# A change to a kernel

A Trainium2 kernel in raw Bass. Each change is traced through the code before it is run; then its result is given, and at the end why.

## The inputs

From the reference program:

~~~python
D_MODEL = 1024
BATCH = 1
SEQ = 512
DEPTH = 2
HEAD_DIM = 64
N_HEADS = 16
D_MIX = N_HEADS * HEAD_DIM
N_HEADS_A = 8
N_KV_A = 2
WINDOW = 128
N_HEADS_B = 4
MOBA_BLOCK = 256
MOBA_TOPK = 3
N_HEADS_C = 4
C_KV_LATENT = 128
N_IDX_HEADS = 4
IDX_DIM = 64
DSA_TOPK = 256
D_FF = 2816
N_BUCKETS = 32
MAX_DISTANCE = 128
RMS_EPS = 1e-6
Q_BLOCK = 128
A_Q = N_HEADS_A * HEAD_DIM
A_KV = N_KV_A * HEAD_DIM
B_QKV = N_HEADS_B * HEAD_DIM
C_Q = N_HEADS_C * HEAD_DIM
C_QIDX = N_IDX_HEADS * IDX_DIM
COL_SIZES = (A_Q, A_KV, A_KV, B_QKV, B_QKV, B_QKV, C_Q, C_KV_LATENT, C_QIDX, IDX_DIM, N_IDX_HEADS)
D_IN = A_Q + 2 * A_KV + 3 * B_QKV + C_Q + C_KV_LATENT + C_QIDX + IDX_DIM + N_IDX_HEADS
N_A_LAYERS = DEPTH // 2
N_B_LAYERS = DEPTH - N_A_LAYERS
A_HEADS = 8
A_HEAD_DIM = D_MODEL // A_HEADS // 2
B_HEADS = 16
B_HEAD_DIM = D_MODEL // B_HEADS
CONV_WIDTH = 3
SUBLN_EPS = 1e-5
NEG_INF = -1e30
_drawn_inputs = setup_inputs
def setup_inputs(seed=0):
    out = dict(first_inputs(seed))
    for name, value in second_inputs(seed + 1).items():
        if name != "x":
            out[name + "_2"] = value
    return out
def setup_inputs(seed=0):
    import zlib
    import numpy as np
    out = dict(_drawn_inputs(seed))
    spreads = {}
    factors = {'a_lam_q1_2': 3.794, 'a_lam_k1_2': 3.22, 'b_f_2': 25.896, 'b_norm_pre_2': 6.304}
    for name, (base, spread) in spreads.items():
        noise = np.random.default_rng([zlib.crc32(name.encode()), seed]).standard_normal(out[name].shape)
        drawn = base * np.exp(spread * noise) if base else spread * noise
        out[name] = __import__('jax').numpy.asarray(drawn.astype(out[name].dtype))
    for name, factor in factors.items():
        out[name] = (out[name] * factor).astype(out[name].dtype)
    return out
~~~

## The kernel

This version passes the check below. Parts that the changes do not touch are left out, as marked.

~~~python
import math
from contextlib import ExitStack
import numpy as np
import concourse.bass as bass
from concourse import mybir
T, D, F, P = 512, 1024, 2816, 128
DEPTH, HD = 2, 64
KT, NT = D // P, T // P
FB = F // P
HALVES = 2
FH = FB // HALVES
BUCKETS, MAX_DIST, WINDOW = 32, 128, 128
D_IN, D_KVF = 2244, 2064
HA, HB, HC, HI = 8, 4, 4, 4
# ... lines 15 to 19 left out
NEAR = 2 * P
SPAN = T + P
PACK = P * NT * (NT + 1) // 2
LAMBDA_INIT = 0.8 - 0.6 * math.exp(0.0)
QA, KA, VA, QB, KB, VB, QC, CKV, QI, KI = 0, 4, 5, 6, 8, 10, 12, 14, 15, 17
W_IN_ORDER = [KI, QI, QI + 1, CKV] + list(range(CKV))
KI_COLS = D_IN - KI * P
FG_ROW, FG_COLS = 96, 112
# ... lines 28 to 36 left out
TURN_AT = {0: 0, 1: 0, 3: T - P, 2: 0}
SLOT_AT = {0: 0, 1: T, 3: 2 * T - P, 2: 2 * T}
# ... lines 39 to 48 left out
def program(nc, A, out, stages):
# ... lines 50 to 64 left out
    MIX = {n: i for i, n in enumerate(n for n in stages if n[:3] == "mix")}
# ... lines 66 to 98 left out
    T_FIRST = {n: KT * i for i, n in enumerate(n for n in stages if n in CHAINED)}
    USED = {n: (KT - 1) * i for i, n in enumerate(n for n in [m for m in stages if m[:4] == "ffn2"] + ["fox_q"])}
# ... lines 101 to 106 left out
    PL_FIRST = {n: 16 * i for i, n in enumerate(n for n in stages if n[:3] in ("mix", "fox"))}
    FF = {n: FB * i for i, n in enumerate(n for n in stages if n[:3] in ("ffn", "con"))}
    CV = {n: FB * i for i, n in enumerate(n for n in stages if n[:4] == "conv")}
    ctx = ExitStack()
    with ctx:
        where = [nc.sbuf_base + (-nc.sbuf_base) % 32]
        def room(size):
            at = where[0]
            where[0] += size + (-size) % 32
            assert where[0] <= nc.sbuf_usable_end, where[0]
            return at
        def put(name, shape, at=None, dt=f32):
            size = 4 * int(np.prod(shape[1:]))
            return nc.alloc_sbuf_tensor_at(name, shape, dt, offset=room(size) if at is None else at)
        def sem(name):
            return ctx.enter_context(nc.semaphore(name))
        xres = put("xres", [P, KT, T])
        h_hi, h_lo = (put(n, [P, KT, T], dt=f32r) for n in ("h_hi", "h_lo"))
        raw = [put(f"w_raw{i}", [P, FH, P]) for i in range(2)]
        w_hi = [put(f"w_hi{i}", [P, FH, P], dt=f32r) for i in range(2)]
        w_lo = [put(f"w_lo{i}", [P, FH, P], dt=f32r) for i in range(2)]
        bias_at = room(4 * (HA * NEAR + (HB + HC) * T))
        bias_win = put("bias_win", [P, HA, NEAR], bias_at)
# ... lines 130 to 137 stand in the diff
        proj = put("proj", [P, 24, T], big_at)
        pen_bias = [put(f"pen_bias{i}", [P, PACK], big_at + 4 * (18 * T + i * PACK)) for i in range(2)]
        val_at = room(4 * 8 * T)
        v_win = put("v_win", [P, NT, P], val_at)
        v_blk = put("v_blk", [P, NT, 2 * P], val_at + 4 * T)
        v_sp = put("v_sp", [P, NT, HD], val_at + 4 * 3 * T)
        k_swap = put("k_swap", [P, T], val_at + 4 * 4 * T)
        k_idx = put("k_idx", [P, T], val_at + 4 * 6 * T)
        k_sp = put("k_sp", [P, T], val_at + 4 * 7 * T)
        v_all = put("v_all", [P, NT, D], val_at)
        acc = put("acc", [P, KT, T], val_at)
        xtok = put("xtok", [P, NT, D], val_at)
        prob_at = room(2 * 4 * PACK)
        score_at = room(4 * PACK)
        pair = [put("probs0", [P, PACK], prob_at), put("probs1", [P, PACK], prob_at + 4 * PACK)]
        third = put("probs2", [P, PACK], score_at)
        in_proj = put("probs2_mix", [P, PACK], big_at + 4 * CKV * T)
        PROBS = {"mix": pair + [in_proj], "fox": pair + [third],
                 "diff": pair + [third, put("probs3", [P, PACK], bias_at)]}
        rel = put("rel", [P, HI, T], prob_at)
        score = put("score", [P, PACK], score_at)
        ckv_n = put("ckv_n", [P, T], prob_at + 4 * HI * T)
        gated = put("gated", [P, T], prob_at)
        gate_r = put("gate_r", [P, T], prob_at + 8 * T)
        tap_g = put("tap_g", [P, T], prob_at + 4 * T)
        tap_v = put("tap_v", [P, T], prob_at + 8 * T)
        prod = put("prod", [P, T], prob_at + 12 * T)
        scaled_g, scaled_v = put("scaled_g", [P, T], prob_at + 16 * T), put("scaled_v", [P, T], score_at)
        norm_t = [put(f"norm_t{i}", [P, T], prob_at + 4 * i * T) for i in range(4)]
        biased_at = room(4 * PACK)
        biased = put("biased", [P, PACK], biased_at)
# ... lines 169 to 174 stand in the diff
        v_sp_t = put("v_sp_t", [P, T], big_at + 4 * 23 * T)
        ssq, rms, rstd = put("ssq", [P, T]), put("rms", [P, T]), put("rstd", [P, T])
        ident, ones = put("ident", [P, P]), put("ones", [P, P])
        gain_rows, gains = put("gain_rows", [P, P], turned_at), put("gains", [P, P])
        conv_rows = [put(f"conv_rows{i}", [4 * FB, P], turned_at + 4 * P * (1 + i)) for i in range(4)]
        conv = put("conv", [P, DEPTH, 4, 2 * FB])
        onehot = [put(f"onehot{i}", [BUCKETS + 1, SPAN], bias_at + 4 * SPAN * i) for i in range(2)]
        table, table2 = put("table", [BUCKETS + 1, 16]), put("table2", [BUCKETS + 1, 8])
        brow = [put(f"brow{i}", [16, SPAN], bias_at + 4 * SPAN * (2 + i)) for i in range(3)]
        w_kvup = put("w_kvup", [P, DEPTH, P])
        few_rows = put("few_rows", [DEPTH + 1, P], turned_at + 4 * P * 8)
        g_few = put("g_few", [P, DEPTH + 1])
        g_ckv, g_sub = g_few[:, 0:DEPTH], g_few[:, DEPTH:DEPTH + 1]
        sinks, nsinks = put("sinks", [P, DEPTH, HA]), put("nsinks", [P, DEPTH, HA])
        lam_in, lam_t = put("lam_in", [P, 4, HD], turned_at + 4 * P * 5), put("lam_t", [P, 2, HD], turned_at + 4 * P * 7)
        lam_e = put("lam_e", [P, 2])
        nlam = put("nlam", [P, 1])
        spare = put("spare", [P, 1])
        eps_c, sub_eps, mean_p = put("eps_c", [P, 1]), put("sub_eps", [P, 1]), put("mean_p", [P, P])
        nmax, psum_r, recip = (put(n, [P, 4, NT]) for n in ("nmax", "psum_r", "recip"))
# ... lines 195 to 199 left out
        bank = [ctx.enter_context(nc.psum_tensor(f"bank{i}", [P, T], f32)) for i in range(8)]
# ... lines 201 to 203 left out
        STATB, OUT = bank[2], bank[7]
        SCORES = [bank[0], bank[1], bank[3], bank[4]]
        DOTS = [bank[3], bank[4], bank[5], bank[6]]
        TURN = [bank[5], bank[6], bank[2]]
# ... lines 208 to 237 left out
        lam_ready, fg_one, fg_ready, decay_in = sem("lam_ready"), sem("fg_one"), sem("fg_ready"), sem("decay_in")
# ... lines 239 to 267 left out
        def keys(job, i):
            first = P * max(0, i - 1) if job["window"] else 0
            return first, P * (i + 1) - first
# ... lines 271 to 284 left out
        gain_at, at = {}, 0
        for g in GAINS:
            for l in range(GAIN_ROWS.get(g, 1)):
                gain_at[g, l] = at
                at += KT
# ... lines 290 to 305 left out
        CONV_FF = {n: sum(FB for m in stages[:i] if kind(m) == "conv") for i, n in enumerate(stages)}
# ... lines 307 to 315 left out
        def _(sp):
# ... lines 317 to 325 left out
            def ff(name, up_a, up_b, down):
                for hf in range(HALVES):
                    c = BASE[name] + 30 * hf
                    first = hf * FH * P
                    with sp.Fori(1 if c == 0 else 0, FH) as j:
                        for s, w in enumerate((up_a, up_b)):
                            load(c + s, w[:, :, DS(first + P * j, P)], j)
# ... lines 333 to 343 left out
            for n, g in enumerate(GAINS):
# ... lines 345 to 363 left out
            sp.dma_start(bf_col[FG_ROW:FG_ROW + 16, :],
                          A["b_f_2"].rearrange("(h a) -> h a", a=1)).then_inc(small_in, 16)
            for n, w in enumerate(("a_lam_q1_2", "a_lam_k1_2", "a_lam_q2_2", "a_lam_k2_2")):
                sp.dma_start(lam_in[:, n, :],
                              A[w].rearrange("l d -> (l d)").partition_broadcast(P)).then_inc(small_in, 16)
            for name in stages:
# ... lines 370 to 374 left out
                elif kind(name) == "mix":
                    w = kview(A["w_in"], l)
                    for i, cb in enumerate(W_IN_ORDER[:4]):
# ... lines 378 to 397 left out
        def _(pool):
            steps = [0]
            def chain(ins):
                steps[0] += 1
                ins.then_inc(pool_step, 1)
                pool.wait_ge(pool_step, steps[0])
            chain(nc.gpsimd.memset(ident[:, :], 0.0))
            chain(nc.gpsimd.affine_select(out=ident[:, :], in_=ident[:, :], compare_op=ALU.not_equal, fill=1.0,
                                          base=0, pattern=[[-1, P]], channel_multiplier=1))
            chain(nc.gpsimd.memset(ones[:, :], 1.0))
            chain(nc.gpsimd.memset(table[BUCKETS:BUCKETS + 1, :], 1.0))
            chain(nc.gpsimd.memset(table2[BUCKETS:BUCKETS + 1, :], 1.0))
            chain(nc.gpsimd.memset(eps_c[:, :], RMS_EPS))
            chain(nc.gpsimd.memset(sub_eps[:, :], SUBLN_EPS))
            nc.gpsimd.memset(mean_p[:, :], 1.0 / P).then_inc(consts, 1)
            def sum_squares(wait_block, src, n=KT):
                for k in range(n):
                    wait_block(k)
                    if k == 0:
                        chain(nc.gpsimd.tensor_tensor(ssq[:, :], src[:, k, :], src[:, k, :], ALU.mult))
                        continue
                    chain(nc.gpsimd.tensor_tensor(psq[:, :], src[:, k, :], src[:, k, :], ALU.mult))
                    add = nc.gpsimd.tensor_tensor(ssq[:, :], ssq[:, :], psq[:, :], ALU.add)
                    if k < n - 1:
                        chain(add)
                    else:
                        add.then_inc(ssq_ready, 1)
            def store_bias_rows():
                for r, (_, _, heads) in enumerate(TABLES):
# ... lines 427 to 432 left out
            def normalise(stage, v):
# ... lines 434 to 438 left out
                for i in range(NT // 2):
                    tile = buf[:, off(i):off(i) + keys(job, i)[1]]
                    ins = nc.gpsimd.tensor_scalar(tile, tile, recip[:, g % 4, i:i + 1], None, ALU.mult)
# ... lines 442 to 453 left out
            for name in stages:
# ... lines 455 to 460 left out
                        spread_bias(bias_far[:, :, :], 1, T)
                    for i in range(1, NT):
                        pool.wait_ge(score_ready, 3 * MIX[name] + i)
                        own = score[:, off(i) + P * i:off(i + 1)]
                        nc.gpsimd.affine_select(out=own, in_=own, compare_op=ALU.is_ge, fill=MASKED, base=0,
                                                pattern=[[-1, P]], channel_multiplier=1).then_inc(score_masked, 1)
                    for v in range(N_HEADS[name]):
                        normalise(name, v)
                        if v in (9, 10, 12, 13):
                            select((9, 10, 12, 13).index(v))
                if name == "diff":
                    pool.wait_ge(tab_dram, 16 * len(TABLES))
                    if MIX:
                        pool.wait_ge(s_biased, NT * JOB[name])
                    spread_bias(bias_diff[:, :, :], 2, T)
                    for v in range(KT):
                        normalise(name, v)
                if name == "fox":
                    pool.wait_ge(o_ready, OUTB["fox"])
                    chain(nc.gpsimd.memset(causal[:, :], 0.0))
# ... lines 481 to 495 stand in the diff
                    sum_squares(lambda k: wait_evacuated(pool, out_units[name] + k), acc, KT - 1)
                    for k in range(KT):
                        pool.wait_ge(t_ready, T_FIRST[name] + k + 1)
                        nc.gpsimd.tensor_tensor(xres[:, k, :], xres[:, k, :], norm_t[k % 4][:, :], ALU.add).then_inc(x_done, 1)
                before = name
        @block.scalar
        def _(act):
            def hi(c, j=0, also=None):
                if c >= len(UNIT):
                    return
                nk, cols = UNIT[c]
                if also is not None:
                    act.wait_ge(*also)
                if c >= 2:
                    act.wait_ge(mm_done, c - 1 + 2 * j)
                act.wait_ge(raw_full[c % 2], 16 * (c // 2 + 1) + 16 * j)
                nc.scalar.activation(w_hi[c % 2][:, 0:nk, 0:cols], raw[c % 2][:, 0:nk, 0:cols],
                                     ACT.Copy).then_inc(hi_ready, 1)
            def root(name, n):
                nc.scalar.activation(spare[:, :], eps_c[:, :], ACT.Sqrt)
# ... lines 516 to 549 left out
            def gated_ff(name):
                for hf in range(HALVES):
                    c = BASE[name] + 30 * hf
                    def pair(j):
                        at, jj = (c + 2 * j, 0) if isinstance(j, int) else (c + 2, j - 1)
# ... lines 555 to 557 left out
                        if at in FIRST:
                            act.wait_ge(*product)
                        else:
                            hi(at + 2, jj)
                            hi(at + 3, jj, also=product)
# ... lines 563 to 569 left out
            def conv_ff(name):
# ... lines 571 to 574 left out
                for hf in range(HALVES):
                    c = BASE[name] + 30 * hf
                    cv = CV[name] + FH * hf
                    def pair(j, first=False):
                        at, jj = (c + 2 * j, 0) if isinstance(j, int) else (c + 2, j - 1)
                        if not first:
# ... lines 581 to 583 left out
                        early = first and hf == 0
                        if early:
                            act.wait_ge(*made_g)
                        else:
                            hi(at + 2, jj, also=made_g)
                        if not first:
# ... lines 590 to 593 left out
                        else:
                            hi(at + 3, jj, also=made_v)
# ... lines 596 to 598 left out
                    pair(0, first=True)
# ... lines 600 to 605 left out
            def turn_values(stage, groups):
                for g, dst in enumerate(groups):
# ... lines 608 to 626 left out
            def probs_out(stage, v):
                g = HEAD[stage] + v
                for n, group in enumerate(TURN_GROUPS):
# ... lines 630 to 691 left out
            def channel_rows():
# ... lines 693 to 698 left out
                for r, (_, _, heads) in enumerate(TABLES):
# ... lines 700 to 705 left out
            for name in stages:
# ... lines 707 to 722 left out
                elif kind(name) == "mix":
                    l = MIX[name]
                    for i, cb in enumerate(W_IN_ORDER):
# ... lines 726 to 743 left out
                                ins = nc.scalar.activation(rel[:, h, 0:w], DOTS[h][:, 0:w], ACT.Relu, scale=SCALE)
                            ins.then_inc(rel_ready, 1)
                        if i == 8:
                            root("ckv_" + name, P)
                        if i == 14:
                            act.wait_ge(kvup_done, l + 1)
                            nc.scalar.activation(k_sp[0:HD, :], OUT[0:HD, :], ACT.Copy)
                            nc.scalar.activation(k_sp[HD:P, :], OUT[0:HD, :], ACT.Copy)
                            nc.scalar.activation(v_sp_t[HD:P, :], OUT[HD:P, :], ACT.Copy).then_inc(kv_ready, 1)
                    turn_values(name, [v_win[:, :, :], v_blk[:, :, 0:P], v_blk[:, :, P:2 * P], v_sp[:, :, :]])
                    attention(name)
                    down_parts(c + 18, name)
                elif kind(name) == "diff":
                    for i in range(2, 3 * KT):
                        hi(c + i + 2)
                    turn_values(name, [v_all[:, :, P * g:P * (g + 1)] for g in range(KT)])
                    attention(name)
                    down_parts(c + 3 * KT, None)
                elif kind(name) == "fox":
                    z, e, u, cq, ck = (t[FG_ROW:FG_ROW + 16, :] for t in fgate)
# ... lines 764 to 770 stand in the diff
                            act.wait_ge(fg_act, 1)
                            nc.scalar.activation(e, z, ACT.Abs).then_inc(fg_act, 1)
                            act.wait_ge(fg_act, 2)
                            nc.scalar.activation(e, e, ACT.Exp, scale=-1.0).then_inc(fg_act, 1)
                            act.wait_ge(fg_one, 1)
                            nc.scalar.activation(cq, u, ACT.Ln).then_inc(fg_act, 1)
                        if i == 2 * KT - 1:
                            for k in range(KT):
                                h_high("fox_q", k)
                    turn_values(name, [v_all[:, :, P * g:P * (g + 1)] for g in range(KT)])
                    attention(name)
                    down_parts(c + 1 + 3 * KT, None)
                elif kind(name) == "conv":
                    conv_ff(name)
                if name in CHAINED:
                    wait_evacuated(act, out_units[name] + KT - 1)
                    nc.scalar.activation(sq[1][:, :], acc[:, KT - 1, :], ACT.Square).then_inc(sq_ready, 1)
                    root("post_" + name, D)
            for t in range(NT):
                for a in range(2):
                    act.wait_ge(y_turned, 2 * t + a + 1)
                    nc.scalar.activation(xtok[:, t, T * a:T * (a + 1)], bank[3 + 2 * (t % 2) + a][:, :],
                                         ACT.Copy).then_inc(y_out, 1)
        @block.vector
        def _(dve):
            steps = [0]
            def mark(ins):
# ... lines 798 to 800 left out
            def chain(ins):
                dve.wait_ge(dve_step, mark(ins))
            def lo(c, j=0):
# ... lines 804 to 807 left out
                nc.vector.tensor_tensor(w_lo[c % 2][:, 0:nk, 0:cols], raw[c % 2][:, 0:nk, 0:cols],
                                        w_hi[c % 2][:, 0:nk, 0:cols].bitcast(f32), ALU.subtract).then_inc(lo_ready, 1)
# ... lines 810 to 814 left out
            def h_low(name, k):
                g, l = PRE_GAIN[name]
                dve.wait_ge(hhi_ready, KT * PRE[name] + k + 1)
                nc.vector.scalar_tensor_tensor(h_lo[:, k, :], xres[:, k, :], gain(g, l, k), h_hi[:, k, :].bitcast(f32),
                                               ALU.mult, ALU.subtract).then_inc(h_ready, 1)
            def post(name):
# ... lines 821 to 823 left out
                for k in range(KT + lag):
                    if k < KT:
                        if k >= 4:
                            dve.wait_ge(x_done, X_FIRST[name] + k - 3)
                        nc.vector.scalar_tensor_tensor(norm_t[k % 4][:, :], acc[:, k, :], gain(g, l, k), rstd2[:, :],
                                                       ALU.mult, ALU.mult).then_inc(t_ready, 1)
                    if k >= lag and name in NEXT:
                        h_low(NEXT[name], k - lag)
            def divided(c, dst, j=0, rows=slice(0, P)):
                dve.wait_ge(mm_done, c + 1 + 2 * j)
                nc.vector.tensor_tensor(dst, result(c)[rows, :], rstd[rows, :], ALU.mult).then_inc(bank_free[c % 2], 1)
            def act_low(count, jj):
                dve.wait_ge(acthi_ready, count)
                nc.vector.tensor_tensor(act_lo[:, DS(jj, 1), :], prod[:, :].rearrange("p (o n) -> p o n", o=1),
                                        act_hi[:, DS(jj, 1), :].bitcast(f32), ALU.subtract).then_inc(act_ready, 1)
            def output_gemm(c, how, name):
                def take(c, n, j=0):
# ... lines 841 to 843 left out
                    if how == "half":
                        ins = nc.vector.scalar_tensor_tensor(xres[:, DS(n, 1), :], got, 0.5, xres[:, DS(n, 1), :],
                                                             ALU.mult, ALU.add)
                    elif how == "add":
                        ins = nc.vector.tensor_tensor(xres[:, DS(n, 1), :], got, xres[:, DS(n, 1), :], ALU.add)
                    elif how == "set":
                        ins = nc.vector.tensor_scalar(acc[:, DS(n, 1), :], got, 1.0, None, ALU.mult)
                    else:
                        ins = nc.vector.tensor_tensor(acc[:, DS(n, 1), :], got, acc[:, DS(n, 1), :], ALU.add)
# ... lines 853 to 867 left out
            def gated_ff(name):
                for hf in range(HALVES):
                    c = BASE[name] + 30 * hf
                    a0 = FF[name] + FH * hf
                    def pair(j):
                        at, jj = (c + 2 * j, 0) if isinstance(j, int) else (c + 2, j - 1)
                        divided(at, scaled_g[:, :], jj)
                        if at not in FIRST:
                            lo(at + 2, jj)
                        dve.wait_ge(silu_ready, a0 - CONV_FF[name] + 1 + j)
                        nc.vector.tensor_tensor(gate_r[:, :], gated[:, :], rstd[:, :], ALU.mult).then_inc(gate_ready, 1)
                        dve.wait_ge(gate_ready, a0 - CONV_FF[name] + 1 + j)
                        dve.wait_ge(mm_done, c + 2 + 2 * j)
                        nc.vector.tensor_tensor(prod[:, :], gate_r[:, :], result(at + 1)[:, :],
                                                ALU.mult).then_inc(bank_free[(c + 1) % 2], 1)
                        if at not in FIRST:
                            lo(at + 3, jj)
# ... lines 885 to 891 left out
            def conv_ff(name):
                l = int(name[-1])
                for hf in range(HALVES):
                    c = BASE[name] + 30 * hf
                    a0, cv = FF[name] + FH * hf, CV[name] + FH * hf
                    def taps(dst, src, ch, count):
                        dve.wait_ge(tap_ready, count)
                        nc.vector.scalar_tensor_tensor(dst[:, 1:T], src[:, 0:T - 1], conv[:, l, 1, DS(ch, 1)],
                                                       dst[:, 1:T], ALU.mult, ALU.add).then_inc(conv_step, 1)
                        dve.wait_ge(conv_step, count)
                        nc.vector.scalar_tensor_tensor(dst[:, 2:T], src[:, 0:T - 2], conv[:, l, 0, DS(ch, 1)],
                                                       dst[:, 2:T], ALU.mult, ALU.add).then_inc(conv_done, 1)
                    def pair(j, first=False):
                        at, jj = (c + 2 * j, 0) if isinstance(j, int) else (c + 2, j - 1)
                        if not first:
                            dve.wait_ge(prod_ready, cv + j)
                        divided(at, scaled_g[:, :], jj)
                        if at not in FIRST:
                            lo(at + 2, jj)
                        if not first:
                            act_low(a0 + j, j - 1)
                        taps(tap_g, scaled_g, hf * FH + j, 2 * cv + 1 + 2 * j)
                        divided(at + 1, scaled_v[:, :], jj)
                        if at not in FIRST:
                            lo(at + 3, jj)
                        taps(tap_v, scaled_v, FB + hf * FH + j, 2 * cv + 2 + 2 * j)
                        dve.wait_ge(conv_done, 2 * cv + 2 + 2 * j)
                        if not first:
                            dve.wait_ge(act_ready, a0 + j)
                        dve.wait_ge(gelu_ready, cv + 1 + j)
                        nc.vector.tensor_tensor(prod[:, :], gated[:, :], tap_v[:, :], ALU.mult).then_inc(prod_ready, 1)
                    pair(0, first=True)
# ... lines 924 to 928 left out
            def index_scores(name, t):
# ... lines 930 to 932 left out
                chain(nc.vector.tensor_scalar(dst, rel[:, 0, 0:w], w_idx[:, t, 0:1], None, ALU.mult))
                for h in range(1, HI):
                    ins = nc.vector.scalar_tensor_tensor(dst, rel[:, h, 0:w], w_idx[:, t, h:h + 1], dst, ALU.mult, ALU.add)
                    if h < HI - 1:
                        chain(ins)
# ... lines 938 to 940 left out
            def topk_rounds(name, first, last):
                per = TOPK // 8
                for n in range(first, last):
# ... lines 944 to 947 left out
                    chain(nc.vector.max(top8[:, :], tile))
                    chain(nc.vector.match_replace(tile, top8[:, :], tile, TAKEN))
                    if r == per - 1:
                        nc.vector.tensor_scalar(tile, tile, TAKEN / 2, MASKED / SCALE, ALU.is_gt,
                                                ALU.mult).then_inc(pen_ready, 1)
            def bias_max(stage, n):
# ... lines 954 to 958 left out
                for i in range(NT):
# ... lines 960 to 966 left out
                    nc.vector.tensor_tensor_reduce(biased[:, off(i):off(i) + w], SCORES[i][:, 0:w], job["bias"](i), -SCALE,
# ... lines 968 to 972 left out
            def invert_sums(stage, v):
# ... lines 974 to 979 left out
                if job["window"]:
                    dve.wait_ge(sink_ready, HA * MIX[stage] + v + 1)
                    chain(nc.vector.tensor_tensor(psum_r[:, g % 4, :], psum_r[:, g % 4, :], sink_e[:, g % 4, :], ALU.add))
# ... lines 983 to 985 left out
            def later_tiles(stage, n):
                ring = PROBS[kind(stage)]
                for i in range(NT // 2, NT):
                    tile = ring[n % len(ring)][:, off(i):off(i) + keys(softmax_job(stage, n), i)[1]]
                    ins = nc.vector.tensor_scalar(tile, tile, recip[:, n % 4, i:i + 1], None, ALU.mult)
                return ins
            def difference(v):
# ... lines 993 to 995 left out
                chain(nc.vector.reciprocal(recip[:, m + 1, :], psum_r[:, m + 1, :]))
                chain(nc.vector.tensor_scalar(recip[:, m + 1, :], recip[:, m + 1, :], nlam[:, 0:1], None, ALU.mult))
                chain(later_tiles("diff", 2 * v))
                dve.wait_ge(first_ready, v + 1)
                for i in range(NT):
                    ins = nc.vector.scalar_tensor_tensor(a[:, off(i):off(i + 1)], b[:, off(i):off(i + 1)],
                                                         recip[:, m + 1, i:i + 1], a[:, off(i):off(i + 1)], ALU.mult, ALU.add)
# ... lines 1003 to 1014 left out
            def head_out(stage, v):
                if stage != "diff" and v % 2:
                    dve.wait_ge(ohi_ready, OUTB[stage] + v // 2 + 1)
                    nc.vector.tensor_tensor(h_lo[:, v // 2, :], OUT[:, :], h_hi[:, v // 2, :].bitcast(f32),
                                            ALU.subtract).then_inc(o_ready, 1)
# ... lines 1020 to 1022 left out
            def sub_normalise(v):
                dve.wait_ge(sub_root, v + 1)
                nc.vector.scalar_tensor_tensor(proj[:, 2 * KT + v, :], proj[:, v, :], g_sub, proj[:, KT + v, :],
                                               ALU.mult, ALU.mult).then_inc(sub_norm, 1)
            def sub_low(v):
                dve.wait_ge(ohi_ready, OUTB["diff"] + v + 1)
                nc.vector.tensor_tensor(h_lo[:, v, :], proj[:, 2 * KT + v, :], h_hi[:, v, :].bitcast(f32),
                                        ALU.subtract).then_inc(o_ready, 1)
# ... lines 1031 to 1072 left out
            def small_values():
                dve.wait_ge(rows_out, 2 + 2 * DEPTH)
                dve.wait_ge(small_in, 16 * N_SMALL)
                chain(nc.vector.tensor_scalar(nsinks[:, :, :], sinks[:, :, :], -1.0, None, ALU.mult))
                chain(nc.vector.tensor_scalar(g_sub, g_sub, 1.0 - LAMBDA_INIT, None, ALU.mult))
                chain(nc.vector.tensor_tensor(lam_t[:, :, :], lam_in[:, 0:4:2, :], lam_in[:, 1:4:2, :], ALU.mult))
                nc.vector.reduce_sum(lam_e[:, :], lam_t[:, :, :], AX.X).then_inc(lam_ready, 1)
            def make_lambda():
                dve.wait_ge(lam_ready, 2)
                chain(nc.vector.tensor_tensor(nlam[:, :], lam_e[:, 1:2], lam_e[:, 0:1], ALU.subtract))
                chain(nc.vector.tensor_scalar(nlam[:, :], nlam[:, :], -LAMBDA_INIT, None, ALU.add))
            for name in stages:
# ... lines 1085 to 1092 left out
                if name == "final":
                    for k in range(KT + 1):
                        if k < KT:
                            nc.vector.scalar_tensor_tensor(xres[:, k, :], xres[:, k, :], gain("final_norm", 0, k), rstd[:, :],
                                                           ALU.mult, ALU.mult).then_inc(x_done, 1)
# ... lines 1098 to 1104 left out
                elif kind(name) == "mix":
                    l = MIX[name]
                    for i, cb in enumerate(W_IN_ORDER):
# ... lines 1108 to 1111 left out
                        if i == 4:
                            dve.wait_ge(idxw_turned, l + 1)
                            chain(nc.vector.tensor_scalar(w_idx[:, 1:NT, :],
                                                          OUT[:, 0:HI * (NT - 1)].rearrange("p (t h) -> p t h", h=HI),
                                                          HI ** -0.5, None, ALU.mult))
                        if i in (4, 5, 6):
                            index_scores(name, i - 3)
                        if i == 9:
                            invert("ckv_" + name)
                            nc.vector.scalar_tensor_tensor(ckv_n[:, :], proj[:, CKV, :], g_ckv[:, l:l + 1], rstd2[:, :],
                                                           ALU.mult, ALU.mult).then_inc(ckvn_ready, 1)
                        if i >= 5:
                            topk_rounds(name, min(3 * (i - 5), EARLY_ROUNDS), min(3 * (i - 4), EARLY_ROUNDS))
                    attention(name)
                    output_gemm(c + 18, "add", name)
                elif kind(name) == "diff":
                    make_lambda()
                    for i in range(3 * KT):
                        divided(c + i, proj[:, i, :])
                        if i >= 2:
                            lo(c + i + 2)
                    attention(name)
                    output_gemm(c + 3 * KT, "set", None)
                elif kind(name) == "fox":
                    z, e, u, cq, ck = (t[FG_ROW:FG_ROW + 16, :] for t in fgate)
                    for i in range(1 + 3 * KT):
                        if i == 0:
                            gates = slice(FG_ROW, FG_ROW + 16)
                            divided(c, z, 0, gates)
                        else:
# ... lines 1142 to 1162 stand in the diff
                    attention(name)
                    output_gemm(c + 1 + 3 * KT, "set", None)
                elif kind(name) == "conv":
                    conv_ff(name)
                if name in CHAINED:
                    post(name)
        @block.tensor
        def _(pe):
            def gemm(c, x_hi, x_lo, ready, count, j=0, release=False):
                b = c % 2
                nk, cols = UNIT[c]
                pe.wait_ge(lo_ready, c + 1 + 2 * j)
                if c - 2 not in FIRST:
                    pe.wait_ge(bank_free[b], XT_USES + c // 2 + j)
                for k in range(nk):
                    pe.wait_ge(ready, count + k + 1)
                    for n, (w, x) in enumerate(((w_hi, x_hi), (w_hi, x_lo), (w_lo, x_hi))):
                        mm = nc.tensor.matmul(result(c)[0:cols, :], w[b][:, k, 0:cols], x[:, k, :],
                                              start=(k == 0 and n == 0), stop=(k == nk - 1 and n == 2))
                    if release and k < nk - 1:
                        mm.then_inc(h_used, 1)
                mm.then_inc(mm_done, 1)
            def gemm_both(c, count):
# ... lines 1186 to 1188 left out
                for k in range(KT):
                    pe.wait_ge(h_ready, count + k + 1)
                    for s in range(2):
                        b = (c + s) % 2
                        cols = UNIT[c + s][1]
                        for n, (w, x) in enumerate(((w_hi, h_hi), (w_hi, h_lo), (w_lo, h_hi))):
                            mm = nc.tensor.matmul(result(c + s)[0:cols, :], w[b][:, k, 0:cols], x[:, k, :],
                                                  start=(k == 0 and n == 0), stop=(k == KT - 1 and n == 2))
                        if k == KT - 1:
                            mm.then_inc(mm_done, 1)
# ... lines 1199 to 1206 left out
            def gemm_pairs(c, n, x_hi, x_lo, ready, count, first=0):
                with pe.Fori(first, n // 2) as j:
                    for s in range(2):
                        gemm(c + 2 * first + s, x_hi, x_lo, ready, count, j - first if first else j)
# ... lines 1211 to 1213 left out
            def stat_of_sums(name):
# ... lines 1215 to 1217 left out
                mm = nc.tensor.matmul(STATB[:, :], ones[:, :], ssq[:, :], start=True, stop=alone)
                if not alone:
                    pe.wait_ge(sq_ready, SQ_FIRST[name] + 1)
                    mm = nc.tensor.matmul(STATB[:, :], ones[:, :], sq[1][:, :], start=False, stop=True)
                mm.then_inc(sum_ready, 1)
            def stat_of_squares(name, blocks):
                stat_free(name)
                for k, b in enumerate(blocks):
                    pe.wait_ge(sq_ready, SQ_FIRST[name] + k + 1)
                    mm = nc.tensor.matmul(STATB[:, :], ones[:, :], b, start=(k == 0), stop=(k == len(blocks) - 1))
                mm.then_inc(sum_ready, 1)
            def turn_values(stage, groups):
                for g, (src, width, rows) in enumerate(groups):
                    if g >= 2:
                        pe.wait_ge(vt_ready, VT_FIRST[stage] + g - 1)
                    for b in range(NT):
                        mm = nc.tensor.transpose(TURN[g % 2][:, width * b:width * (b + 1)], src[:, P * b:P * (b + 1)],
                                                 ident[rows, rows])
                    mm.then_inc(vt_turned, 1)
                pe.wait_ge(vt_ready, VT_FIRST[stage] + len(groups))
            def scores(stage, n):
                job, g = softmax_job(stage, n), JOB[stage] + n
                for i in range(NT):
                    first, w = keys(job, i)
                    if g:
                        pe.wait_ge(s_biased, NT * (g - 1) + i + 1)
                    mm = nc.tensor.matmul(SCORES[i][:, 0:w], job["q"][:, P * i:P * (i + 1)], job["k"][:, first:first + w],
# ... lines 1245 to 1252 stand in the diff
                pe.wait_ge(o_sq, v + 1)
                nc.tensor.matmul(OUT[:, :], mean_p[:, :], proj[:, KT + v, :], start=True, stop=True).then_inc(sub_sum, 1)
            def turn(stage, v):
                g = HEAD[stage] + v
                n = 2 * v if stage == "diff" else v
                job = softmax_job(stage, n)
                ring = PROBS[kind(stage)]
                src = ring[n % len(ring)]
                pe.wait_ge(pn_ready, g + 1)
                if stage != "diff":
                    pe.wait_ge(pl_ready, PL_FIRST[stage] + v + 1)
                if g:
                    pe.wait_ge(pt_act, 2 * g)
                    pe.wait_ge(pt_dve, g)
                for bank_t, blocks in zip(TURN, TURN_GROUPS):
                    for b in blocks:
                        last = min(b + 1, NT - 1) if job["window"] else NT - 1
                        for i in range(b, last + 1):
                            col, to = off(i) + P * b - keys(job, i)[0], TURN_AT[b] + P * (i - b)
                            mm = nc.tensor.transpose(bank_t[:, to:to + P], src[:, col:col + P], ident[:, :])
                    mm.then_inc(pt_turned, 1)
            def values(stage, v):
# ... lines 1275 to 1284 left out
                for b in range(NT):
                    at = SLOT_AT[b]
                    if window:
# ... lines 1288 to 1292 left out
                        mm = nc.tensor.matmul(OUT[rows, cols], head_values(stage, v, b), probs_t[:, at:at + P],
                                              start=(b == 0), stop=True)
                    else:
                        mm = nc.tensor.matmul(OUT[rows, P * b:T], head_values(stage, v, b), probs_t[:, at:at + T - P * b],
                                              start=(b == 0), stop=(b == NT - 1))
                mm.then_inc(pv_done, 1)
# ... lines 1299 to 1322 left out
            for k in range(KT):
                if k >= 2:
                    pe.wait_ge(bank_free[k % 2], k // 2)
                for t in range(NT):
                    mm = nc.tensor.transpose(bank[k % 2][:, P * t:P * (t + 1)], xtok[:, t, P * k:P * (k + 1)], ident[:, :])
                mm.then_inc(x_turned, 1)
            pe.wait_ge(gains_in, 16 * len(GAINS))
            nc.tensor.transpose(bank[5][:, 0:P], gain_rows[:, :], ident[:, :]).then_inc(gains_turned, 1)
            def channel_rows():
# ... lines 1332 to 1339 left out
                for r, (tab, hot, heads) in enumerate(TABLES):
# ... lines 1341 to 1345 left out
            for name in stages:
# ... lines 1347 to 1351 left out
                if kind(name) in ("ffn", "conv"):
                    for hf in range(HALVES):
# ... lines 1354 to 1359 left out
                        gemm_pairs(c + 30 * hf, 2 * FH, h_hi, h_lo, h_ready, h0, first=0 if hf else 2)
                        gemm_pairs(c + 30 * hf + 2 * FH, KT, act_hi, act_lo, act_ready, FF[name] + FH * hf)
                elif kind(name) == "mix":
                    l = MIX[name]
                    first_units(name, c, h0)
                    for i in range(2, 8):
                        gemm(c + i, h_hi, h_lo, h_ready, h0)
                        if i == 3:
                            wait_evacuated(pe, c)
                            pe.wait_ge(shifted, 2 * l + 1)
                            for t in range(1, NT):
                                mm = nc.tensor.transpose(OUT[:, HI * (t - 1):HI * t], proj[HD:KI_COLS, KI, P * t:P * (t + 1)],
                                                         ident[HD:KI_COLS, HD:KI_COLS])
                            mm.then_inc(idxw_turned, 1)
                            wait_evacuated(pe, c + 2)
                        if 3 <= i <= 5:
# ... lines 1376 to 1379 left out
                            for h in range(HI):
                                r = HD * (h % 2)
                                mm = nc.tensor.matmul(DOTS[h][:, 0:w], proj[r:r + HD, QI + h // 2, P * t:P * (t + 1)],
                                                      proj[0:HD, KI, 0:w] if r == 0 else k_idx[HD:P, 0:w],
                                                      start=True, stop=True)
                            mm.then_inc(dots_ready, 1)
# ... lines 1386 to 1399 left out
                    gemm_pairs(c + 18, KT - 2, h_hi, h_lo, o_ready, OUTB[name])
                    gemm(c + 16 + KT, h_hi, h_lo, o_ready, OUTB[name])
                    gemm(c + 17 + KT, h_hi, h_lo, o_ready, OUTB[name], release=True)
                elif kind(name) == "diff":
                    first_units(name, c, h0)
                    gemm(c + 2, h_hi, h_lo, h_ready, h0)
                    gemm(c + 3, h_hi, h_lo, h_ready, h0)
                    gemm_pairs(c, 3 * KT, h_hi, h_lo, h_ready, h0, first=2)
                    wait_evacuated(pe, c + 3 * KT - 2)
                    wait_evacuated(pe, c + 3 * KT - 1)
                    turn_values(name, [(proj[:, 2 * KT + g, :], P, slice(0, P)) for g in range(KT)])
                    attention(name)
                    gemm_pairs(c + 3 * KT, KT, h_hi, h_lo, o_ready, OUTB[name])
                elif kind(name) == "fox":
                    first_units(name, c, h0)
                    gemm(c + 2, h_hi, h_lo, h_ready, h0)
                    gemm(c + 3, h_hi, h_lo, h_ready, h0)
                    gemm_pairs(c + 4, 2 * KT - 4, h_hi, h_lo, h_ready, h0)
                    gemm(c + 2 * KT, h_hi, h_lo, h_ready, h0, release=True)
                    gemm_pairs(c + 1 + 2 * KT, KT, h_hi, h_lo, h_ready, KT * PRE["fox_q"])
# ... lines 1420 to 1426 stand in the diff
                    stat_of_sums("post_" + name)
            for t in range(NT):
                for a in range(2):
                    if t >= 2:
                        pe.wait_ge(y_out, 2 * (t - 2) + a + 1)
                    for k in range(4 * a, 4 * a + 4):
                        wait_x(pe, stages[-1] if stages else None, k)
                        mm = nc.tensor.transpose(bank[3 + 2 * (t % 2) + a][:, P * (k % 4):P * (k % 4 + 1)],
                                                 xres[:, k, P * t:P * (t + 1)], ident[:, :])
                    mm.then_inc(y_turned, 1)
_INS = ["x", "rel_bias_table", "ffn1_norm", "ffn1_w_gate", "ffn1_w_up", "ffn1_w_down", "mix_norm", "w_in", "attn_sinks",
        "kv_norm_c", "w_kv_up_c", "w_out", "ffn2_norm", "ffn2_w_gate", "ffn2_w_up", "ffn2_w_down", "final_norm",
        "rel_bias_2", "a_norm_pre_2", "a_norm_post_2", "a_w_qkv_2", "a_lam_q1_2", "a_lam_k1_2", "a_lam_q2_2",
        "a_lam_k2_2", "a_subln_2", "a_w_o_2", "kv_norm_2", "w_kvf_2", "b_f_2", "b_norm_pre_2", "b_norm_post_2",
        "b_w_q_2", "b_w_o_2", "ffn_norm_pre_2", "ffn_norm_post_2", "ffn_w_in_2", "ffn_conv_w_2", "ffn_conv_b_2",
        "ffn_w_out_2"]
def kernel(**inputs):
    import concourse.bacc as bacc
    from concourse.bass_utils import run_bass_kernel_spmd
    nc = bacc.Bacc("TRN2", target_bir_lowering=False, num_devices=1)
# ... lines 1447 to 1456 left out
~~~

## The check

Each version is built for the chip and then run in the instruction-level simulator with its race detector on. The run must end, and the outputs must be finite and agree with the reference within bounds. A version can fail by a data race, a semaphore race, a deadlock, NaN or inf, wrong values, a read of memory that it has not written, or a refusal by the build. The simulator fills memory that was never written with NaN and refuses most reads of bytes that still belong to an earlier tile. The race detector takes semaphore waits and drains, with what follows from them, as order. Queue order serves between TensorE's matmuls and transposes, except in the row-tile case below; on another engine it does not order a compute instruction's write after an earlier compute instruction's read, whatever the distance. It also counts as data races, when nothing orders them, two engines on one PSUM bank and 32-partition quadrant, reads included; two matmuls from different row tiles of one tiling mode into one bank and quadrant; and two Pool instructions in which different Q7 cores both read or both write the same 16 partitions, the cores being counted from each operand's start partition. A wait on an engine's compute instruction covers its earlier compute instructions. Most reads of SBUF or PSUM bytes last written under another tensor's name are refused, padding included.

## Change 1, to the kernel above

~~~diff
--- before.py
+++ after.py
@@ -130,8 +130,8 @@
         bias_far = put("bias_far", [P, HB + HC, T], bias_at + 4 * HA * NEAR)
         bias_diff = put("bias_diff", [P, 8, T], bias_at + 4 * HA * NEAR)
         causal = put("causal", [P, T], bias_at)
-        decay_q = put("decay_q", [P, 4, T], bias_at + 4 * T)
-        decay_k = put("decay_k", [P, 4, T], bias_at + 4 * 5 * T)
+        decay_q = put("decay_q", [P, 4, T], bias_at + 4 * T, f32r)
+        decay_k = put("decay_k", [P, 4, T], bias_at + 4 * 5 * T, f32r)
         big_at = room(4 * 24 * T)
         act_hi = put("act_hi", [P, FH, T], big_at, f32r)
         act_lo = put("act_lo", [P, FH, T], big_at + 4 * FH * T, f32r)
@@ -169,6 +169,7 @@
         sq = [put(f"sq{i}", [P, T], biased_at + 4 * i * T) for i in range(2)]
         psq = put("psq", [P, T], biased_at + 0)
         fgate = [put(f"fgate{i}", [P, T], prob_at + 4 * i * T) for i in range(5)]
+        fparts = [put(f"fparts{i}", [P, T], prob_at + 4 * at * T, f32r) for i, at in enumerate((0, 1, 2, 4))]
         turned_at = room(4 * PACK)
         probs_t = put("probs_t", [P, PACK], turned_at)
         rstd2 = put("rstd2", [P, T], turned_at)
@@ -481,15 +482,15 @@
                     chain(nc.gpsimd.affine_select(out=causal[:, :], in_=causal[:, :], compare_op=ALU.is_ge,
                                                   fill=MASKED / SCALE, base=T - P, pattern=[[-1, T]],
                                                   channel_multiplier=1))
-                    chain(nc.gpsimd.memset(decay_q[:, :, :], 1.0))
-                    chain(nc.gpsimd.memset(decay_k[:, :, :], 1.0))
+                    chain(nc.gpsimd.memset(decay_q[:, :, :].bitcast(f32), 1.0))
+                    chain(nc.gpsimd.memset(decay_k[:, :, :].bitcast(f32), 1.0))
                     pool.wait_ge(fg_ready, 1)
                     for h in range(16):
                         row, col = 32 * (h % 4), h // 4
-                        pool.dma_start(decay_q[row + 1:row + 2, col, :],
-                                       fgate[3][FG_ROW + h:FG_ROW + h + 1, :]).then_inc(decay_in, 16)
-                        pool.dma_start(decay_k[row:row + 1, col, :],
-                                       fgate[4][FG_ROW + h:FG_ROW + h + 1, :]).then_inc(decay_in, 16)
+                        for n, part in enumerate(fparts):
+                            to, r = (decay_q, row + n) if n < 2 else (decay_k, row + n)
+                            pool.dma_start(to[r:r + 1, col, :],
+                                           part[FG_ROW + h:FG_ROW + h + 1, :]).then_inc(decay_in, 16)
                     for v in range(N_HEADS[name]):
                         normalise(name, v)
                 if name in CHAINED:
@@ -764,7 +765,7 @@
                     for i in range(1 + 3 * KT):
                         if i >= 2:
                             hi(c + i + 2)
-                        if i == 0:
+                        if i == 4:
                             wait_evacuated(act, c)
                             nc.scalar.activation(z, z, ACT.Identity, bias=bf_col[FG_ROW:FG_ROW + 16, :],
                                                  scale=1.0).then_inc(fg_act, 1)
@@ -1142,21 +1143,28 @@
                             divided(c + i, proj[:, i - 1, :])
                         if i >= 2:
                             lo(c + i + 2)
-                        if i == 0:
+                        if i == 5:
                             dve.wait_ge(fg_act, 3)
                             nc.vector.tensor_scalar(u, e, 1.0, None, ALU.add).then_inc(fg_one, 1)
                             dve.wait_ge(fg_one, 1)
                             chain(nc.vector.tensor_scalar(ck, u, -1.0, None, ALU.add))
                             chain(nc.vector.tensor_tensor(e, e, ck, ALU.subtract))
+                        if i == 7:
                             dve.wait_ge(fg_act, 4)
                             chain(nc.vector.reciprocal(u, u))
                             chain(nc.vector.tensor_tensor(e, e, u, ALU.mult))
                             chain(nc.vector.tensor_tensor(e, e, cq, ALU.add))
+                        if i == 9:
                             chain(nc.vector.scalar_tensor_tensor(z, z, 0.0, e, ALU.min, ALU.subtract))
                             chain(nc.vector.tensor_scalar(z, z, 1.0 / SCALE, None, ALU.mult))
                             chain(nc.vector.memset(u, 1.0))
                             chain(nc.vector.tensor_tensor_scan(cq, u, z, 0.0, ALU.mult, ALU.add))
-                            nc.vector.tensor_scalar(ck, cq, -1.0, None, ALU.mult).then_inc(fg_ready, 1)
+                        if i == 11:
+                            high, low, minus_high, minus_low = (t[FG_ROW:FG_ROW + 16, :] for t in fparts)
+                            chain(nc.vector.tensor_copy(high, cq))
+                            chain(nc.vector.tensor_tensor(low, cq, high.bitcast(f32), ALU.subtract))
+                            chain(nc.vector.tensor_scalar(minus_high, high.bitcast(f32), -1.0, None, ALU.mult))
+                            nc.vector.tensor_scalar(minus_low, low.bitcast(f32), -1.0, None, ALU.mult).then_inc(fg_ready, 1)
                         if i == 2 * KT - 1:
                             for k in range(KT):
                                 h_low("fox_q", k)
@@ -1245,8 +1253,8 @@
                                           start=True, stop="decay" not in job)
                     if "decay" in job:
                         row, col = 32 * (job["decay"] % 4), job["decay"] // 4
-                        mm = nc.tensor.matmul(SCORES[i][:, 0:w], decay_q[row:row + 2, col, P * i:P * (i + 1)],
-                                              decay_k[row:row + 2, col, first:first + w], start=False, stop=True,
+                        mm = nc.tensor.matmul(SCORES[i][:, 0:w], decay_q[row:row + 4, col, P * i:P * (i + 1)],
+                                              decay_k[row:row + 4, col, first:first + w], start=False, stop=True,
                                               tile_position=(row, 0))
                     mm.then_inc(s_ready, 1)
             def sub_sums(v):
@@ -1420,7 +1428,7 @@
                     wait_evacuated(pe, c + 3 * KT - 1)
                     wait_evacuated(pe, c + 3 * KT)
                     turn_values(name, [(proj[:, KT + g, :], P, slice(0, P)) for g in range(KT)])
-                    pe.wait_ge(decay_in, 16 * 32)
+                    pe.wait_ge(decay_in, 16 * 64)
                     attention(name)
                     gemm_pairs(c + 1 + 3 * KT, KT, h_hi, h_lo, o_ready, OUTB[name])
                 if name in CHAINED:
~~~

### Trace

1. The diff, hunk by hunk.
 - `decay_q`, `decay_k` become f32r at the same offsets, `bias_at + 4*T` and `bias_at + 4*5*T`.
 - New `fparts`: four f32r names at `prob_at + 4*at*T`, at = 0, 1, 2, 4, over fgate slots z, e, u, ck.
 - Pool: two memsets through `.bitcast(f32)`; 64 DMAs instead of 32 on `decay_in`, sourced from `fparts`.
 - ACT: the gate block moves from `i == 0` to `i == 4`; semaphores `fg_act`, `fg_one`.
 - DVE: the gate block is split over i = 5, 7, 9, 11, with a new split into high and low and their negatives; `fg_ready` comes at i = 11.
 - PE `scores`: the decay matmul takes rows `row:row + 4` instead of two.
 - PE: the `decay_in` wait becomes `16 * 64`.

2. Space. `room(4 * (HA * NEAR + (HB + HC) * T))` is 4*(2048 + 4096) = 24576 bytes per partition. `decay_k` ends at 4*9*T = 18432, so it stays inside. `fparts` ends at 4*5*T = 10240 above `prob_at`, the end that `fgate` already had. No `room` call is added, so the total does not change.

3. Do the four parts give the right sum? For head h, row = 32*(h % 4). Parts n = 0, 1 go to `decay_q` rows row, row+1 (high, low). Parts n = 2, 3 go to `decay_k` rows row+2, row+3 (minus high, minus low). The memsets leave 1.0 in `decay_q` rows row+2, row+3 and `decay_k` rows row, row+1. The contraction over 4 rows gives high_i + low_i - high_j - low_j, which is cq_i - cq_j. The last head, h = 15, has row 96 and col 3, rows 96 to 99, which is in range. The arithmetic is right.

4. Names and first writes. `high` is written over z's bytes after the chained scan, the last reader of z. `low` goes over e, last read by the `scalar_tensor_tensor` at i = 9, also chained. `minus_high` goes over u, read by the chained scan; `minus_low` over ck, last read by a chained subtract at i = 5. The DMAs read rows 96 to 111 under the `fparts` names, written under those names before `fg_ready`. The wait on the last DVE instruction covers the earlier ones. Name ownership therefore holds.

5. Is an f32r DMA allowed from this queue? The Trainium skill's DMA page says a float32r destination always casts and that casts belong to SWDGE, issued from GpSimd. `pool.dma_start` is that queue, so the engine suits the operand.

6. Counts on `decay_in`: 16 heads times 4 parts is 64 DMAs of 16 each, 1024 = `16 * 64`. The wait asks for the full total, so no intermediate value can satisfy it.

7. Decay matmul: K = 4 from a start partition of 0, 32, 64 or 96 still occupies one 32-row strip, and `tile_position=(row, 0)` agrees with it. Both operands are f32r. The Trainium skill does not say whether an f32r matmul has extra limits in a row tile; nothing printed points to one.

8. Now the moved gate blocks. On ACT at i = 4 the order is: `hi(c + i + 2)`, that is hi(c+6); `wait_evacuated(act, c)`; Identity (fg_act 1); wait 1, Abs (2); wait 2, Exp (3); `act.wait_ge(fg_one, 1)`; Ln (4). Only then does ACT reach i = 5 and issue hi(c+7).
 On DVE each trip is: `divided(c + i, ...)`, then `if i >= 2: lo(c + i + 2)`, then the gate parts. At i = 5 that is divided(c+5), lo(c+7), then `dve.wait_ge(fg_act, 3)` and the add that increments `fg_one`.
 Question: can DVE reach the add while ACT stands at `fg_one >= 1`?

9. Test of lo(c+7). It computes `w_lo = raw - w_hi`, with `w_hi[(c+7) % 2]` written by hi(c+7) and marked by `.then_inc(hi_ready, 1)`. The wait lines of `lo` are left out. The dependency itself is printed, however: `lo` reads `w_hi`, and PE's `gemm` waits on `lo_ready`, not on `hi_ready`. In the passing version `lo` must therefore be what orders itself after the matching `hi`, or its read would race ACT's write.
 So lo(c+7) needs hi(c+7), which comes on ACT after `act.wait_ge(fg_one, 1)`.

10. By-passes for the cycle. Could hi(c+7) be issued earlier? The fox loop on ACT issues hi only as `hi(c + i + 2)` for i >= 2: i = 2 gives c+4, i = 3 gives c+5, i = 4 gives c+6, i = 5 gives c+7. The DVE loop pairs lo the same way at equal i, and the `diff` stage shows the same pairing. The early return `c >= len(UNIT)` does not apply, because fox has 1 + 24 + 8 units and c+7 is among the first. Could `fg_one` rise from elsewhere? The printed increment is the one at DVE i = 5, and it sits after lo(c+7) in DVE's program order.
 The old placement had no such knot: at i = 0 neither loop calls hi or lo, so DVE reached the add directly after divided(c).

11. State at the stop. ACT has fg_act = 3 and waits for fg_one >= 1 with hi(c+6) done. DVE has finished i = 4, with divided(c+4) and lo(c+6). PE can then produce unit c+5 and c+6, so divided(c+5) passes. DVE next stands in lo(c+7) for the hi_ready count that hi(c+7) would bring. PE runs out at unit c+7, lacking `lo_ready`. `fg_ready` never rises, so Pool also stands, and nothing else can release either side.

12. The later pieces, i = 7 (fg_act 4), 9 and 11, would be in order once past i = 5: Ln writes cq before DVE's read of it, and the i = 9 scan then overwrites cq behind chained steps. No earlier fault turned up in the sums, names or counts of steps 2 to 7. The forecast is a hang in the fox stage on every schedule: ACT at i = 4 waits for DVE's `fg_one` add, and DVE at i = 5 waits in lo(c+7) for ACT's next hi.

Verdict before the run: it deadlocks (chance of passing: 4 in 100).

### Result

The version deadlocked.

~~~text
DeadlockException: Deadlock detected!
simulate(): machine quiescent with 10 timeline(s) still parked — deadlock:
  Core 0: DVE waits for ACT, ACT waits for DVE.
  The program has branches, so an instruction said to be still to come may never run.
  Core 0: DVE is stuck at I-8361 (TensorTensor, kernel.py:809): hi_ready (Sem102) is 391 and must be >= 392. ACT I-4161 (Activation, kernel.py:513) would add 1, but comes 2 instructions after I-4158, where ACT is stuck; 41 more instructions would add to it.
  Core 0: ACT is stuck at I-4158 (Activation, kernel.py:777): fg_one (Sem175) is 0 and must be >= 1. DVE I-8363 (TensorScalarPtr, kernel.py:1148) would add 1, but comes 1 instruction after I-8361, where DVE is stuck.
  Core 0: PE is stuck at I-14973 (EventSemaphore, just before kernel.py:1188): lo_ready (Sem103) is 391 and must be >= 392. DVE I-8361 (TensorTensor, kernel.py:809) would add 1, but DVE is stuck at it; 41 more instructions would add to it.
  Core 0: PL is stuck at I-1587 (DMACopy, kernel.py:492): fg_ready (Sem176) is 0 and must be >= 1. DVE I-8414 (TensorScalarPtr, kernel.py:1167) would add 1, but comes 29 instructions after I-8361, where DVE is stuck.
~~~

## Trying a fix

Step 9, with step 8's order, found it: DVE's stop at `hi_ready` 391 of 392 is `lo(c + 7)`, and ACT's at `fg_one` 0 of 1 is the Ln wait before `hi(c + 7)`. The add must precede `lo(c + 7)`; the trip `i == 4` supplies that.

~~~diff
--- before.py
+++ after.py
@@ -1144,5 +1144,5 @@
                         if i >= 2:
                             lo(c + i + 2)
-                        if i == 5:
+                        if i == 4:
                             dve.wait_ge(fg_act, 3)
                             nc.vector.tensor_scalar(u, e, 1.0, None, ALU.add).then_inc(fg_one, 1)
~~~

At `i == 4` DVE needs only `hi(c + 6)`, which ACT issues before its gate block. Identity, Abs and Exp then bring `fg_act` to 3, the add raises `fg_one`, and Ln completes before `hi(c + 7)`. The later trips keep their order, and no count or space changes. The remaining risk is what the hang hid: the f32r DMAs, the bitcast memsets and the four-row f32r matmul have not yet run. A pass is more likely than not. Chance of passing: 80 in 100.

The patched version passed the check.

The pass confirms the cure; the patched version was not run on a chip. DVE gives up the one-trip gap before waiting for Exp. "The add must precede `lo(c + 7)`" is too strong: ACT's `fg_one` wait and Ln could instead move to a later trip. "DVE needs only `hi(c + 6)`" omits `mm_done` for `divided(c + 4)`. The bitcast memsets had already run: the hang's message has Pool at `fg_ready`, past both chained memsets. No run tested the f32r hunks alone.

## Why change 1 failed

The deciding rule comes from the code's in-order streams and semaphores: a wait cannot be met when each side's signal is queued behind its own wait. Before the change both gate blocks stood at i = 0, where neither loop calls hi or lo, so nothing separated the two sides. A chip would hang too: the Trainium skill's page "Debugging Trainium Hangs" names unsatisfiable semaphore waits as a cause. No chip run was made.

The trace in hindsight. Steps 8 to 11 decided it, and they hold. Step 9 inferred the `hi_ready` wait of `lo`, whose lines are left out, from its printed read of `w_hi`; the message prints it. Step 11's state at the stop agrees with the message.

The f32r DMA of step 5 and the four-row f32r matmul of step 7 had not been reached when the run stopped; the patched version keeps both, so the check accepts them there. Step 12's forecast that i = 7, 9 and 11 are in order is likewise borne out.

To carry over. When a block with a cross-engine handshake moves into another loop trip, list on each engine what stands before the signal and after the wait, in that trip and in the trips around it, and check that neither side's signal lies behind a wait for work that the other has queued after its own wait.
